# A change to a kernel

A Trainium2 kernel in raw Bass. Each change is traced through the code before it is run; then its result is given, and at the end why.

## The inputs

From the reference program:

~~~python
D_MODEL = 1024
BATCH = 1
SEQ = 512
DEPTH = 2
DEC_BATCH = 1
DEC_SEQ = 32
PAST_LEN = 256
CHUNK = 64
HEAD_DIM = 64
H_A = 8
H_B = 4
H_C = 16
D_A = H_A * HEAD_DIM
D_B = H_B * 2 * HEAD_DIM
D_C = H_C * HEAD_DIM
IN_AB = 3 * D_A + 3 * D_B
IN_C = 3 * D_C + H_C
A_LEFT_CHUNKS = 8
A_PAST = A_LEFT_CHUNKS * CHUNK
A_BAND = A_PAST + CHUNK
REL_CLIP = 128
D_FF = 2816
N_SUB = 3
MACARON_W = 0.5
Q_BLOCK = 128
EPS = 1e-6
NEG_INF = -1e30
FORGET_BIAS_INIT = 3.0
ATTN_SCALE = HEAD_DIM ** -0.5
kernel_name = 'hybrid_chunk_stream_encoder_step'
_drawn_inputs = setup_inputs
def setup_inputs(seed: int = 0) -> dict:
    key = jax.random.key(seed)
    ks = jax.random.split(key, 32)
    n_even = (DEPTH + 1) // 2
    n_odd = DEPTH // 2
    a_win = min(A_PAST, PAST_LEN)
    def nrm(k, shape, s):
        return jax.random.normal(k, shape, jnp.float32) * s
    return {
        'x_prompt': nrm(ks[0], (BATCH, SEQ, D_MODEL), 1.0),
        'x_sample': nrm(ks[1], (DEC_BATCH, DEC_SEQ, D_MODEL), 1.0),
        'c_prompt': nrm(ks[2], (BATCH, D_MODEL), 1.0),
        'c_sample': nrm(ks[3], (DEC_BATCH, D_MODEL), 1.0),
        'cache_a_k': nrm(ks[4], (n_even, DEC_BATCH, a_win, H_A, HEAD_DIM), 1.0),
        'cache_a_v': nrm(ks[5], (n_even, DEC_BATCH, a_win, H_A, HEAD_DIM), 1.0),
        'cache_b_k': nrm(ks[6], (n_even, DEC_BATCH, PAST_LEN, H_B, 2 * HEAD_DIM), 1.0),
        'cache_b_v': nrm(ks[7], (n_even, DEC_BATCH, PAST_LEN, H_B, 2 * HEAD_DIM), 1.0),
        'cache_c_k': nrm(ks[8], (n_odd, DEC_BATCH, PAST_LEN, H_C, HEAD_DIM), 1.0),
        'cache_c_v': nrm(ks[9], (n_odd, DEC_BATCH, PAST_LEN, H_C, HEAD_DIM), 1.0),
        'cache_c_logf': jax.nn.log_sigmoid(FORGET_BIAS_INIT + nrm(ks[10], (n_odd, DEC_BATCH, PAST_LEN, H_C), 1.0)),
        'w_ada': nrm(ks[11], (DEPTH, D_MODEL, 3 * N_SUB * D_MODEL), 0.1 * D_MODEL ** -0.5),
        'b_ada': nrm(ks[12], (DEPTH, 3 * N_SUB * D_MODEL), 0.02),
        'norm_pre': 1.0 + nrm(ks[13], (DEPTH, N_SUB, D_MODEL), 0.05),
        'norm_post': 1.0 + nrm(ks[14], (DEPTH, N_SUB, D_MODEL), 0.05),
        'ffn_w_gate': nrm(ks[15], (DEPTH, 2, D_MODEL, D_FF), D_MODEL ** -0.5),
        'ffn_w_up': nrm(ks[16], (DEPTH, 2, D_MODEL, D_FF), D_MODEL ** -0.5),
        'ffn_w_down': nrm(ks[17], (DEPTH, 2, D_FF, D_MODEL), D_FF ** -0.5),
        'w_in_ab': nrm(ks[18], (n_even, D_MODEL, IN_AB), D_MODEL ** -0.5),
        'w_out_ab': nrm(ks[19], (n_even, D_A + D_B, D_MODEL), (D_A + D_B) ** -0.5),
        'relpos_a': nrm(ks[20], (n_even, H_A, 2 * REL_CLIP + 1), 0.2),
        'lambda_b': nrm(ks[21], (n_even, 4, HEAD_DIM), 0.1),
        'subln_b': 1.0 + nrm(ks[22], (n_even, 2 * HEAD_DIM), 0.05),
        'w_in_c': nrm(ks[23], (n_odd, D_MODEL, IN_C), D_MODEL ** -0.5),
        'b_f': FORGET_BIAS_INIT + nrm(ks[24], (n_odd, H_C), 0.5),
        'w_out_c': nrm(ks[25], (n_odd, D_C, D_MODEL), D_C ** -0.5),
    }
def setup_inputs(seed=0):
    import zlib
    import numpy as np
    out = dict(_drawn_inputs(seed))
    spreads = {}
    factors = {'relpos_a': 2.927}
    for name, (base, spread) in spreads.items():
        noise = np.random.default_rng([zlib.crc32(name.encode()), seed]).standard_normal(out[name].shape)
        drawn = base * np.exp(spread * noise) if base else spread * noise
        out[name] = __import__('jax').numpy.asarray(drawn.astype(out[name].dtype))
    for name, factor in factors.items():
        out[name] = (out[name] * factor).astype(out[name].dtype)
    return out
~~~

## The kernel

This version passes the check below. Parts that the changes do not touch are left out, as marked.

~~~python
from contextlib import ExitStack
import numpy as np
import concourse.bass as bass
from concourse import mybir
F32 = mybir.dt.float32
F32R = mybir.dt.float32r
I32 = mybir.dt.int32
ALU = mybir.AluOpType
ACT = mybir.ActivationFunctionType
AX = mybir.AxisListType
P = 128
DM = 1024
KT = DM // P
SEQ, DEC, PAST = 512, 32, 256
TOK = SEQ + DEC
HALF = TOK // 2
# ... lines 17 to 19 left out
QT = SEQ // P
D_FF = 2816
FT = D_FF // P
HD = 64
REL = 128
NSUB = 6
# ... lines 26 to 28 left out
PSLOTS = 4
NRAW, NREG = 4, 3
KIND = ["ffn", "ab", "ffn", "ffn", "c", "ffn"]
JOB = 512
JOB_U = 4
JB = JOB // P
# ... lines 35 to 39 left out
HEAD = 3
# ... lines 41 to 44 left out
DCH = ((0, 8), (8, 7), (15, 7))
# ... lines 46 to 52 left out
SCORE_STEPS = {0: 2, 2: 2, 4: 4, 8: 2}
TURN_STEPS = {"a": (4, 8, 12), "c": (4, 8, 12), "b": (5, 9, 13), None: (4, 8, 12)}
# ... lines 55 to 66 stand in the diff
    for first, n in jobs.items():
        if first <= step < first + JOB_U:
            return n, step - first
# ... lines 70 to 72 left out
class Plan:
    def __init__(self):
        self.units = {}
# ... lines 76 to 78 left out
        self.hl_last = {}
        self.splits = 0
        self.steps = 0
        self.regular = 0
        self.done = 0
        self.count = {}
    def load(self, name, tiles, split=True, hl=None, behind=None):
# ... lines 86 to 106 stand in the diff
            self.count[name, a] = self.done
    def after(self, name):
        return self.count[name, 1]
def head_order(kind, j):
    if kind == "ffn":
# ... lines 112 to 121 left out
def head_slots(j):
# ... lines 123 to 127 left out
    last = [("d", j - 1, 7, c) for c in range(3)]
# ... lines 129 to 134 left out
def plan():
# ... lines 136 to 140 left out
    for j, kind in enumerate(KIND):
        apart = head_slots(j)
        if kind == "ffn":
            seq = [(x, j, f) for f in range(FT) for x in "gu"]
            steps = {}
            for f, n in GU_JOBS[j].items():
                for q in range(JOB_U):
# ... lines 148 to 154 stand in the diff
                hl = ("l", c - 1) if m == 6 and c > 0 else None
                s.load(("d", j, m, c), DCH[c][1], hl=hl)
                piece(DN_JOBS[j], i)
            for a in (0, 1):
# ... lines 159 to 164 stand in the diff
            if kind == "c":
                s.load(("f", j), KT, hl=("f", 0))
            for st in range(8):
                for k in range(3):
                    hl, behind = apart.get(("q", j, st, k), (None, None))
# ... lines 170 to 182 left out
def program(nc, ins, outs):
# ... lines 184 to 187 left out
    ws = plan()
    U = ws.units
# ... lines 190 to 217 left out
    with ExitStack() as ctx:
        def sem(name):
            return ctx.enter_context(nc.semaphore(name))
        cursor = [((nc.sbuf_base + 63) // 64) * 64]
        def sb_at(name, shape, dt, offset):
            return nc.alloc_sbuf_tensor_at(name, shape, dt, offset=offset)
        def size(shape):
            return int(np.prod(shape[1:])) * 4
# ... lines 226 to 229 left out
        raw = sb("raw", [P, NRAW, KT, P])
# ... lines 231 to 234 left out
        h_hi = sb("h_hi", [P, KT, TOK], F32R)
        lo_at = cursor[0]
        h_lo = sb("h_lo", [P, KT, TOK], F32R)
# ... lines 238 to 240 left out
        work = sb("work", [P, 2, TOK])
        inv_wide = sb_at("inv_wide", [P, 2, P], F32, work_at)
        sums_at = cursor[0]
        sums = sb("sums", [P, 2, 3, HALF])
# ... lines 245 to 247 left out
        acc = sb("acc", [P, 2, JOB])
# ... lines 249 to 275 left out
        union = cursor[0]
        act_hi = sb("act_hi", [P, FT, TOK], F32R)
        act_lo = sb("act_lo", [P, FT, TOK], F32R)
        end = cursor[0]
        assert end <= nc.sbuf_usable_end, (end, nc.sbuf_usable_end)
        slot_hi = {("r", i): w_hi[:, i] for i in range(NREG)}
        slot_lo = {("r", i): w_lo[:, i] for i in range(NREG)}
        def slots(kind, n, at, cols=P):
            for i in range(n):
                hl = sb_at(f"{kind}_slot{i}", [P, 2, KT, cols], F32R, at + i * size([1, 2, KT, cols]))
                slot_hi[kind, i], slot_lo[kind, i] = hl[:, 0], hl[:, 1]
            return at + n * size([1, 2, KT, cols])
# ... lines 288 to 293 stand in the diff
        for i in range(4):
# ... lines 295 to 300 stand in the diff
            return s if len(s.shape) == 4 else s[:, 0:tiles, :]
# ... lines 302 to 307 stand in the diff
        norm_rows = sb_at("norm_rows", [96, P], F32, rows_at + 512)
        ada_rows = sb_at("ada_rows", [72, 2, P], F32, rows_at + 1024)
        lam_in = sb_at("lam_in", [P, 4, HD], F32, rows_at + 2048)
        rel_in = sb_at("rel_in", [8, 257], F32, rows_at + 3072)
        rel_rev = sb_at("rel_rev", [8, 384], F32, rows_at + 3072 + 1056)
# ... lines 313 to 355 left out
        ps_s = ctx.enter_context(nc.psum_tensor("ps_s", [P, 2, 512], F32))
# ... lines 357 to 360 left out
        def bank(b):
            return lin[:, b, 0:HALF]
        def half(a):
            return slice(a * HALF, (a + 1) * HALF)
# ... lines 365 to 386 left out
        unit_done = sem("unit_done")
        hi_done = sem("hi_done")
        hi_half = sem("hi_half")
        lo_done = sem("lo_done")
# ... lines 391 to 405 left out
        gate_read = sem("gate_read")
        prod_done = sem("prod_done")
        act_hi_done = sem("act_hi_done")
        act_lo_done = sem("act_lo_done")
# ... lines 410 to 423 left out
        x_done_p = sem("x_done_p")
        x_done_v = sem("x_done_v")
# ... lines 426 to 431 stand in the diff
        job_coef = sem("job_coef")
# ... lines 433 to 522 left out
        def stages(emit, kind, after_first=None):
# ... lines 524 to 616 left out
        def gu_items():
            return [(f, (a,)) for a in (0, 1) for f in range(HEAD)] + [(f, (0, 1)) for f in range(HEAD, FT)]
        items_gu = gu_items()
        def item_banks(i):
            f, halves = items_gu[i]
# ... lines 622 to 627 stand in the diff
            f, halves = items_gu[i]
            return pair(int(up)) if len(halves) == 2 else bank(2 * int(up) + i % 2)
        def hidden_work(i):
            f, halves = items_gu[i]
            return two(work[:, f % 2, :]) if len(halves) == 2 else work[:, f % 2, half(halves[0])]
        @block.sync
        def _(sp):
            def slot_free(u):
                if u["prev"] is None:
                    return
                prev = U[u["prev"]]
# ... lines 639 to 645 stand in the diff
                turn[0] += 1
                slot_free(u)
                sp.dma_start(raw[:, u["slot"], 0:u["tiles"], 0:cols], src).then_inc(raw_in[u["slot"]], 16)
            def load_ada():
                while turn[0] < len(ws.order) and ws.order[turn[0]][0] == "ada":
# ... lines 651 to 654 left out
                    sp.dma_start(raw[:, u["slot"], 0:KT, :].rearrange("p (k a) n -> p k (a n)", k=2),
                                 job_d(name[1], name[2])).then_inc(raw_in[u["slot"]], 16)
            turn = [0]
            sp.dma_start(c_rows[0:8, :], c_prompt.rearrange("g (k p) -> (g k) p", p=P)).then_inc(const_in, 16)
            sp.dma_start(c_rows[8:16, :], c_sample.rearrange("g (k p) -> (g k) p", p=P)).then_inc(const_in, 16)
# ... lines 660 to 662 left out
            for l in range(2):
                sp.dma_start(ada_rows[:, l, :], b_ada[l].rearrange("(f p) -> f p", p=P)).then_inc(const_in, 16)
# ... lines 665 to 674 left out
            for j, kind in enumerate(KIND):
                if kind == "ffn":
# ... lines 677 to 686 left out
                    for m, c in down_units():
                        k0, tiles = DCH[c]
                        load(("d", j, m, c), down_d[j][m, :, k0:k0 + tiles, :])
                        load_ada()
                else:
                    if kind == "c":
                        load(("f", j), wfl_d, 16)
                    for st in range(8):
                        t = st // 2 if kind == "ab" else st
                        first = 12 * (st % 2) + t if kind == "ab" else t
# ... lines 697 to 724 left out
        def _(pool):
# ... lines 726 to 812 left out
            def kv(st):
                if st.st < 8:
# ... lines 815 to 819 left out
                    if n == "c":
# ... lines 821 to 824 left out
                        if st.st == 0:
                            for c, landed in ((slice(0, SEQ), dk_in[0]), (slice(SEQ, SEQ + PAST + DEC), dk_rest)):
                                for hh in range(2):
                                    pool.dma_start(dk_b[:, 0, hh, c],
                                                   dec_rows[hh][:, c].broadcast_to([P, c.stop - c.start]))\
                                        .then_inc(landed, 16)
# ... lines 831 to 834 left out
                    pool.wait_ge(tr_out, st.at("tr") + (counts[st.kind][st.st + 1]["tr"] - counts[st.kind][st.st]["tr"]))
                    settle(pool)
# ... lines 837 to 847 stand in the diff
                        last_end(j)
                    continue
                pool.wait_ge(unit_done, ws.after(("d", j - 1, 7, 2)))
# ... lines 851 to 862 left out
        def _(pe):
            steps = [0]
            def out_part(j, m, k):
                u = U["o", j, m]
                if k == 0:
                    pe.wait_ge(lo_done, u["idx"] + 1)
                w_h, w_l = slot_hi[u["hl"]], slot_lo[u["hl"]]
# ... lines 870 to 877 left out
            def chunk(name, halves, out, hi, lo, k0=0, first=True, last=True, gradual=None, mid=None):
# ... lines 879 to 881 left out
                w_h, w_l = slot_hi[u["hl"]], slot_lo[u["hl"]]
                for k in range(u["tiles"]):
# ... lines 884 to 891 left out
                                                 stop=last and k == u["tiles"] - 1 and n == 2)
# ... lines 893 to 895 left out
            def pair_chunk(names, a, outs, gradual, mid):
                units = [U[name] for name in names]
# ... lines 898 to 1006 left out
            def head_bank(j, kind, a, i, name):
                if kind == "ffn":
                    item = HEAD * a + i // 2
                    up = name[0] == "u"
                    base = ITEMS * ffn_index(j)
# ... lines 1012 to 1033 left out
            def head(j, kind):
                names = head_order(kind, j)
                for a in (0, 1):
# ... lines 1037 to 1039 left out
                    for i, name in enumerate(names):
                        if i >= 2:
# ... lines 1042 to 1052 stand in the diff
                        if not up and f in sums_at:
                            turn_job(sums_at[f], j)
            def project(j, kind):
                base = ITEMS * ffn_index(j)
                sums_behind = {f + 4: n for f, n in DN_JOBS[j].items()} if kind == "ffn" else {}
                groups_of = out_order(kind, j)
                for part, group in enumerate(groups_of):
                    for i, (name, halves) in enumerate(group):
# ... lines 1061 to 1065 left out
                        for a in halves:
                            if c == 0:
                                if m >= 2:
                                    pe.wait_ge(sq_done, last_before(j, m - 2, a) + 1)
# ... lines 1070 to 1080 stand in the diff
                                mid[2] = {3 if kind == "ffn" else 2: lambda: spread(j, 0, 2)}
                            else:
                                mid[4] = {0: turn_first}
                            mid = mid.get(i)
                        chunk(name, halves, out, *src, k0=DCH[c][0] if kind == "ffn" else 0, first=c == 0,
                              last=kind != "ffn" or c == len(DCH) - 1, mid=mid)
# ... lines 1087 to 1093 left out
            nc.tensor.transpose(ps_s[:, 0, 16:112], norm_rows[:], ident[0:96, 0:96]).then_inc(const_tr, 1)
            nc.tensor.transpose(ps_s[:, 1, 0:72], ada_rows[:, 0, :], ident[0:72, 0:72])
            nc.tensor.transpose(ps_s[:, 1, 72:144], ada_rows[:, 1, :], ident[0:72, 0:72]).then_inc(const_tr, 1)
# ... lines 1097 to 1351 left out
            last = NSUB - 1
            for n, (src, a, t) in enumerate(nat_turns):
                if n == 0:
                    pe.wait_ge(y_done, last_before(last, 6, 1) + 1)
                elif n == 1:
                    pe.wait_ge(y_norm_v, y_norms(last, 0, KT - 1)[1])
# ... lines 1358 to 1363 left out
                if n == 3:
                    pe.wait_ge(y_done, last_before(last, 7, 1) + 1)
# ... lines 1366 to 1370 left out
        def _(act):
            def split(name):
                u = U[name]
                act.wait_ge(raw_in[u["slot"]], u["landed"])
                if u["hl_prev"] is not None:
# ... lines 1376 to 1383 stand in the diff
                    if u["hl_prev"] is not None:
                        act.wait_ge(unit_done, ws.after(u["hl_prev"]))
                t = slice(4 * part, 4 * part + 4)
                nc.scalar.activation(slot_hi[u["hl"]][:, t, :], raw[:, u["slot"], t, :], ACT.Copy)\
                    .then_inc(hi_done if part else hi_half, 1)
            def take(j, m, a):
                n = last_before(j, m, a)
                i = n - 2 * KT * j
# ... lines 1392 to 1401 stand in the diff
                        act.wait_ge(mean_done, 2 + 2 * j + b + 1)
                    elif q > 0:
                        act.wait_ge(sq_added, adds(j, b, q))
                    dst = square_slot(i)
# ... lines 1406 to 1411 left out
                for g, c, h in cols:
                    k = nc.scalar.activation(y[:, m, c], src[:, h], ACT.Identity,
                                             scale=co_gate[:, j % 2, m, g:g + 1], bias=zero[:, 0:1])
# ... lines 1415 to 1429 left out
            def hidden(j, a, tiles):
                for m in tiles:
                    act.wait_ge(pre_done, 2 * KT * j + KT * a + m + 1)
                    act.wait_ge(job_coef, JOB_POS[6 * j + m // JB] + 1)
# ... lines 1434 to 1437 left out
            def gate(j, i):
                base = ITEMS * ffn_index(j)
                f, halves = items_gu[i]
                act.wait_ge(unit_done, ws.count[("g", j, f), halves[-1]])
                if i >= 2:
                    act.wait_ge(act_lo_done, base + i - 1)
                elif j > 0:
                    act.wait_ge(mean_done, 2 + 2 * j)
                nc.scalar.activation(hidden_work(i), gate_out(i, False), ACT.Silu).then_inc(gate_read, 1)
            def act_part(j, i):
                base = ITEMS * ffn_index(j)
                f, halves = items_gu[i]
                act.wait_ge(prod_done, base + i + 1)
                if j == 0 and f == 8:
# ... lines 1452 to 1457 stand in the diff
                a, t = nat_last[n]
                r = rows(t)
                act.wait_ge(nat_ps, len(nat_first) + turn_of("x", n) + 1)
                nc.scalar.activation(x_nat[0:r, t, a * 512:a * 512 + 512], turn_to(turn_of("x", n))[0:r, :], ACT.Copy)\
                    .then_inc(nat_a, 1)
            def tail_ffn(j):
                take(j, 6, 0)
                if j + 1 == NSUB:
# ... lines 1466 to 1469 left out
                    act.wait_ge(unit_done, ws.count[("d", j, 7, 1), 1])
# ... lines 1471 to 1552 left out
            def head_ffn(j):
# ... lines 1554 to 1567 left out
                for i in range(HEAD, 2 * HEAD):
# ... lines 1569 to 1572 left out
                    if i == HEAD + 2:
                        split(("u", j, HEAD))
                    act_part(j, i)
            def gate_up(j):
# ... lines 1577 to 1586 stand in the diff
                act.wait_ge(pv_done, off["c"]["pv"] + (40 if kind == "c" else 0))
                load_table(2 * j + 1, ACT.Sqrt)
# ... lines 1589 to 1594 left out
            def project_ffn(j):
                names = [("d", j, m, c) for m, c in down_units()]
                load_table(2 * j + 1, ACT.Sqrt)
# ... lines 1598 to 1603 stand in the diff
                tail_ffn(j)
            act.wait_ge(const_tr, 1)
            nc.scalar.activation(silu_c[:].rearrange("p k g -> p g k"),
                                 ps_s[:, 0, 0:16].rearrange("p (g k) -> p g k", g=2), ACT.Silu).then_inc(silu_c_done, 1)
# ... lines 1608 to 1610 left out
            nc.scalar.activation(silu_first[:, 0:2], ps_s[:, 0, 0:16:KT], ACT.Silu).then_inc(silu_c_done, 1)
            act.wait_ge(pool_const, 9)
            for m in range(KT):
                if m in X_ACT:
                    act.wait_ge(xt_ps, m + 1)
                    nc.scalar.activation(x[:, m, :], turned_x0(m), ACT.Copy).then_inc(x_copied_a, 1)
# ... lines 1617 to 1770 left out
            def normed_hi(hd, src, src_dec):
# ... lines 1772 to 1774 left out
                nc.scalar.activation(o_hi[:, 4 + hd, SEQ:TOK], src_dec, ACT.Copy).then_inc(o_hi_done, 1)
            def empty_forget():
                for n, (dst, k) in enumerate(((lf_nat, 0), (dqT, 1))):
                    act.wait_ge(fl_ps, 2 + n)
                    nc.scalar.activation(dst[:, 0:QT, :], ps_s[:, k, 0:64].rearrange("p (t h) -> p t h", h=16),
                                         ACT.Copy).then_inc(fl_act, 1)
                    nc.scalar.activation(dst[0:DEC, QT, :], ps_s[0:DEC, k, 64:80], ACT.Copy).then_inc(fl_act, 1)
# ... lines 1782 to 1792 left out
        def _(dve):
            def split(name):
# ... lines 1795 to 1802 stand in the diff
                    dve.wait_ge(hi_done, u["idx"] + 1)
                else:
# ... lines 1805 to 1807 left out
                i = nc.vector.tensor_tensor(slot_lo[u["hl"]][:, t, :], raw[:, u["slot"], t, :],
                                            slot_hi[u["hl"]][:, t, :].bitcast(F32), ALU.subtract)
                if part:
                    i.then_inc(lo_done, 1)
            coef_n = [0]
            def step(ins):
                ins.then_inc(coef, 1)
                coef_n[0] += 1
                dve.wait_ge(coef, coef_n[0])
            def accumulate(n, k):
                u = U["ada", n, k]
                nth = JOB_POS[n] - len(START)
                if k == 0 and nth > 0:
                    dve.wait_ge(job_summed, JOB_POS[n])
                dve.wait_ge(raw_in[u["slot"]], u["landed"])
# ... lines 1823 to 1838 left out
            def coefs(n):
                j, kind, tiles = coef_of(n)
# ... lines 1841 to 2058 left out
            def head_ffn(j):
# ... lines 2060 to 2095 left out
                split(("u", j, HEAD))
            def gate_up(j):
                head_ffn(j)
# ... lines 2099 to 2114 stand in the diff
            def project_ffn(j):
                names = [("d", j, m, c) for m, c in down_units()]
                held = None
# ... lines 2118 to 2123 stand in the diff
                        held = None
                    p = piece_at(DN_JOBS[j], i)
                    if p is not None:
# ... lines 2127 to 2401 left out
def kernel(**inputs):
# ... lines 2403 to 2406 left out
    for name in _INS:
        a = np.ascontiguousarray(inputs[name])
        arrays[f"in_{name}"] = a
        ins.append(nc.dram_tensor(f"in_{name}", a.shape, mybir.dt.from_np(a.dtype), kind="ExternalInput").ap())
# ... lines 2411 to 2414 left out
~~~

## The check

Each version is built for the chip and then run in the instruction-level simulator with its race detector on. The run must end, and the outputs must be finite and agree with the reference within bounds. A version can fail by a data race, a semaphore race, a deadlock, NaN or inf, wrong values, a read of memory that it has not written, or a refusal by the build. The simulator fills memory that was never written with NaN and refuses most reads of bytes that still belong to an earlier tile.

## Change 1, to the kernel above

~~~diff
--- before.py
+++ after.py
@@ -55,12 +55,19 @@
 GU_JOBS = {0: {f: 4 + i for i, f in enumerate((4, 6, 8, 10, 12, 14, 16, 18))},
            2: {f: 16 + i for i, f in enumerate((4, 7, 10, 13, 16, 19))},
            3: {f: 25 + i for i, f in enumerate((4, 7, 10, 13, 16, 19))},
-           5: {4: 34, 8: 35}}
+           5: {3: 34}}
 DN_JOBS = {0: {4 * i: 12 + i for i in range(4)}, 2: {5 * i: 22 + i for i in range(3)},
-           3: {5 * i: 31 + i for i in range(3)}, 5: {}}
+           3: {5 * i: 31 + i for i in range(3)}, 5: {4: 35}}
+SEVEN = {5: range(6, FT)}
+LATE = (range(12, 17), range(17, FT), ())
+PARTS = ("P1", "P5", "P6", "P3", "P7", "P2", "P4")
 JOB_ORDER = list(START) + list(range(4, NJOB))
 JOB_POS = {n: i for i, n in enumerate(JOB_ORDER)}
 ITEMS = 2 * HEAD + FT - HEAD
+def by_seven(j, f):
+    return f in SEVEN.get(j, ())
+def pair_number(j, f):
+    return sum(len(r) for q, r in SEVEN.items() if q < j) + f - SEVEN[j][0]
 def ffn_index(j):
     return KIND[:j].count("ffn")
 def piece_at(jobs, step):
@@ -86,21 +93,34 @@
         slot = len(self.order) % NRAW
         self.raw_used[slot] += 1
         u = dict(name=name, tiles=tiles, slot=slot, landed=16 * self.raw_used[slot], prev=self.raw_last[slot],
-                 idx=None, hl=None, hl_prev=None, behind=behind, acc=None)
+                 idx=None, hl=None, hl_prev=None, behind=behind, acc=None, free=None)
         self.raw_last[slot] = name
-        if split:
-            u["idx"] = self.splits
-            self.splits += 1
+        if split is None:
+            pass
+        elif split:
             if hl is None:
                 hl = ("r", self.regular % NREG)
                 self.regular += 1
-            u["hl"], u["hl_prev"] = hl, self.hl_last.get(hl)
-            self.hl_last[hl] = name
+            self.give(u, hl)
+            u["free"] = u["idx"]
         else:
             self.steps += 4
             u["acc"] = self.steps
         self.units[name] = u
         self.order.append(name)
+    def give(self, u, hl):
+        u["idx"] = self.splits
+        self.splits += 1
+        u["hl"], u["hl_prev"] = hl, self.hl_last.get(hl)
+        self.hl_last[hl] = u["name"]
+    def sums(self, j, f, v, a, b):
+        g, u = self.units["g", j, f], self.units["u", j, f]
+        for key, raw, hl in (("V", u, v), ("A", u, a), ("B", g, b)):
+            w = dict(name=(key, j, f), slot=raw["slot"], landed=raw["landed"], behind=None, acc=None,
+                     tiles=KT // 2 if key == "V" else KT)
+            self.give(w, hl)
+            self.units[key, j, f] = w
+            raw["free"] = w["idx"]
     def step(self, name, halves):
         self.done += 1
         for a in halves:
@@ -148,7 +168,21 @@
                     steps[2 * f + 1 + q] = (n, q)
             for i, name in enumerate(seq):
                 hl, behind = apart.get(name, (None, None))
-                s.load(name, KT, hl=hl, behind=behind)
+                x, _, f = name
+                if by_seven(j, f):
+                    n = f - SEVEN[j][0]
+                    if n == 0 and x == "g":
+                        spare, a, b = (("r", (s.regular + k) % NREG) for k in range(3))
+                        s.hl_last["b", 0] = ("u", j, f - 1)
+                        other = ("b", 0)
+                    if x == "g":
+                        s.load(name, KT, hl=spare)
+                    else:
+                        s.load(name, KT, split=None)
+                        s.sums(j, f, ("v", n % 2), a, b)
+                        a, b, spare, other = b, a, other, spare
+                else:
+                    s.load(name, KT, hl=hl, behind=behind)
                 if i in steps:
                     s.load(("ada",) + steps[i], KT, split=False)
             for i, (m, c) in enumerate(down_units()):
@@ -159,6 +193,12 @@
                 for name in head_order(kind, j):
                     s.step(name, (a,))
             for f in range(HEAD, FT):
+                if by_seven(j, f):
+                    for part in PARTS:
+                        s.step((part, j, f), (0, 1))
+                    for name, part in (("g", "P2"), ("A", "P7"), ("B", "P3"), ("V", "P4")):
+                        s.count[(name, j, f), 1] = s.count[(part, j, f), 1]
+                    continue
                 for x in "gu":
                     s.step((x, j, f), (0, 1))
         else:
@@ -288,6 +328,10 @@
         assert slots("l", 2, lo_at) <= lo_at + size([1, KT, TOK])
         assert slots("x", 3, union + size([1, FT + 10, TOK])) <= end
         slots("e", 3, union + 2 * size([1, KT, TOK]))
+        for i in range(2):
+            hl = sb_at(f"v_slot{i}", [P, 2, KT // 2, P], F32R, sums_at + i * size([1, 2, KT // 2, P]))
+            slot_hi["v", i], slot_lo["v", i] = hl[:, 0], hl[:, 1]
+        assert 2 * size([1, 2, KT // 2, P]) <= size([1, 2, 3, HALF]) + size([1, TOK])
         slot_hi["f", 0], slot_lo["f", 0] = f_hl[:, 0], f_hl[:, 1]
         def first_half(a, f):
             return a[:, f:f + 4, 0:2 * P].rearrange("p f (h n) -> p f h n", h=2)
@@ -295,6 +339,8 @@
             slot_hi["s", i], slot_lo["s", i] = first_half(act_hi, 3 + 4 * i), first_half(act_lo, 3 + 4 * i)
         for i in range(2):
             slot_hi["m", i], slot_lo["m", i] = first_half(act_hi, 8 * i), first_half(act_hi, 8 * i + 4)
+        slot_hi["b", 0], slot_lo["b", 0] = (
+            h[:, 0:4, HALF:HALF + 2 * P].rearrange("p f (h n) -> p f h n", h=2) for h in (h_hi, h_lo))
         def w_tile(s, k):
             return s[:, k // 2, k % 2, :] if len(s.shape) == 4 else s[:, k, :]
         def w_all(s, tiles):
@@ -302,6 +348,14 @@
         def raw_all(u, s):
             r = raw[:, u["slot"], 0:u["tiles"], 0:s.shape[-1]]
             return r.rearrange("p (f h) n -> p f h n", h=2) if len(s.shape) == 4 else r
+        act_f = sb_at("act_f", [P, FT, TOK], F32, union + size([1, FT, TOK]))
+        t_at = union + size([1, 6, TOK])
+        t_hi, t_lo, t_f = {}, {}, {}
+        for k in range(4):
+            at = t_at + k * size([1, 4, TOK])
+            t_hi[k + 1] = sb_at(f"t_hi{k}", [P, 4, HALF], F32R, at)
+            t_lo[k + 1] = sb_at(f"t_lo{k}", [P, 4, HALF], F32R, at + size([1, 2, TOK]))
+            t_f[k + 1] = sb_at(f"t_f{k}", [P, 4, HALF], F32, at + size([1, 2, TOK]))
         x_nat = sb_at("x_nat", [P, QT + 1, DM], F32, union)
         rows_at = union + size([1, QT + 1, DM])
         c_rows = sb_at("c_rows", [16, P], F32, rows_at)
@@ -426,6 +480,14 @@
         pre_done = sem("pre_done")
         h_hi_done = sem("h_hi_done")
         h_lo_done = sem("h_lo_done")
+        t_step = sem("t_step")
+        t_hi_done = sem("t_hi_done")
+        t_lo_done = sem("t_lo_done")
+        w_summed = sem("w_summed")
+        part_copied = sem("part_copied")
+        gate_summed = sem("gate_summed")
+        late_silu = sem("late_silu")
+        up_summed = sem("up_summed")
         acc_step = sem("acc_step")
         acc_folded = sem("acc_folded")
         job_summed = sem("job_summed")
@@ -622,6 +684,17 @@
             if len(halves) == 2:
                 return (0, 1), (2, 3)
             return (i % 2,) * 2, (2 + i % 2,) * 2
+        T_ORDER = (3, 1, 2, 4)
+        def seven_banks(n):
+            if n % 2 == 0:
+                return bank(0), bank(1), ps_s[:, 0, 0:HALF]
+            return bank(2), bank(3), ps_s[:, 1, 0:HALF]
+        def kept(k):
+            return work[:, k // 2, half(k % 2)]
+        def item_of(f):
+            return HEAD + f
+        def t_of(f):
+            return {0: "P5", 1: "P6", 2: "P7", 3: "P4"}[(f - 6) // 4]
         def columns(halves):
             return slice(halves[0] * HALF, (halves[-1] + 1) * HALF)
         def gate_out(i, up):
@@ -639,7 +712,7 @@
                 if prev["acc"] is not None:
                     sp.wait_ge(acc_step, prev["acc"])
                 else:
-                    sp.wait_ge(lo_done, prev["idx"] + 1)
+                    sp.wait_ge(lo_done, prev["free"] + 1)
             def load(name, src, cols=P):
                 u = U[name]
                 assert ws.order[turn[0]] == name, (ws.order[turn[0]], name)
@@ -837,11 +910,39 @@
                     for src, (dp, ds) in zip((k_nat, v_nat), kv_out[n]):
                         pool.dma_start(dp[st.tile_of(0)], src[:, st.new, 0:QT, :]).then_inc(kv_stored[st.new], 16)
                         pool.dma_start(ds[st.tile_of(0)], src[0:DEC, st.new, QT, :]).then_inc(kv_stored[st.new], 16)
+            t_n = [0]
+            def block_sums(j):
+                pool.wait_ge(h_lo_done, 2 * KT * (j + 1))
+                first, second = slice(0, 4), slice(4, 8)
+                def add(out, left, right, op):
+                    nc.gpsimd.tensor_tensor(out, left, right, op).then_inc(t_step, 1)
+                    t_n[0] += 1
+                    pool.wait_ge(t_step, t_n[0])
+                def part(h, tiles, a):
+                    return h[:, tiles, half(a)].bitcast(F32)
+                for k, tiles in ((3, second), (1, first)):
+                    b = 1
+                    minus = (first, 1) if k == 3 else (first, 0)
+                    add(t_f[k][:], part(h_hi, tiles, b), part(h_hi, *minus), ALU.subtract)
+                    add(t_f[k][:], t_f[k][:], part(h_lo, tiles, b), ALU.add)
+                    add(t_f[k][:], t_f[k][:], part(h_lo, *minus), ALU.subtract)
+                add(t_f[2][:], t_f[3][:], part(h_hi, first, 0), ALU.add)
+                add(t_f[2][:], t_f[2][:], part(h_lo, first, 0), ALU.add)
+                add(t_f[4][:], t_f[2][:], part(h_hi, second, 0), ALU.subtract)
+                add(t_f[4][:], t_f[4][:], part(h_lo, second, 0), ALU.subtract)
+            def up_sums(j):
+                for f in SEVEN[j]:
+                    n = pair_number(j, f)
+                    pool.wait_ge(part_copied, 4 * n + 4)
+                    nc.gpsimd.tensor_tensor(kept(3), kept(3), kept(2), ALU.add).then_inc(up_summed, 1)
             dec_rows = dec_scratch.rearrange("h (o n) -> h o n", o=1)
             pool.wait_ge(rel_done, 2)
             pool.dma_start(rel_rows[:, :], rel_rev[:]).then_inc(rel_dram, 16)
             for j, kind in enumerate(KIND):
                 if kind == "ffn":
+                    if j in SEVEN:
+                        block_sums(j)
+                        up_sums(j)
                     if j + 1 < NSUB:
                         ffn_end(j)
                     else:
@@ -1042,11 +1143,47 @@
                             out = {a: head_bank(j, kind, a, i, name)}
                             chunk(name, (a,), out, h_hi, h_lo,
                                   mid={3: lambda: spread(j - 1, 1, 2)} if a == 0 and i == 2 else None)
+            def part_product(name, unit, kh, out, moving, begins, ready=None):
+                u = U[unit]
+                pe.wait_ge(lo_done, u["idx"] + 1)
+                if ready is not None:
+                    pe.wait_ge(*ready)
+                w_h, w_l = slot_hi[u["hl"]], slot_lo[u["hl"]]
+                hi, lo = moving
+                for k in range(4):
+                    for n, (w, mv) in enumerate(((w_h, hi), (w_h, lo), (w_l, hi))):
+                        m = nc.tensor.matmul(out, w_tile(w, 4 * kh + k), mv[:, k, :], start=begins and k == 0 and n == 0,
+                                             stop=k == 3 and n == 2, skip_group_check=not begins)
+                m.then_inc(unit_done, 1)
+                steps[0] += 1
+                assert ws.count[name, 1] == steps[0], (name, steps[0])
+            def seven_products(j, f, i):
+                n, base = pair_number(j, f), ITEMS * ffn_index(j)
+                x_bank, z_bank, w_bank = seven_banks(n)
+                def of_h(tiles, a):
+                    return h_hi[:, tiles, half(a)], h_lo[:, tiles, half(a)]
+                def of_t(k):
+                    return t_hi[k], t_lo[k]
+                first, second = slice(0, 4), slice(4, 8)
+                if f == SEVEN[j][0]:
+                    pe.wait_ge(t_lo_done, 4 * (n // len(SEVEN[j]) + 1))
+                    pe.wait_ge(gate_read, base + i)
+                pe.wait_ge(prod_done, base + i - 1)
+                part_product(("P1", j, f), ("g", j, f), 0, x_bank, of_h(first, 0), True)
+                part_product(("P5", j, f), ("A", j, f), 1, z_bank, of_t(1), True)
+                part_product(("P6", j, f), ("B", j, f), 0, x_bank, of_t(2), False, (part_copied, 4 * n + 1))
+                part_product(("P3", j, f), ("B", j, f), 1, z_bank, of_h(second, 1), False, (part_copied, 4 * n + 2))
+                part_product(("P7", j, f), ("A", j, f), 0, x_bank, of_t(3), False, (part_copied, 4 * n + 3))
+                part_product(("P2", j, f), ("g", j, f), 1, w_bank, of_h(second, 0), True)
+                part_product(("P4", j, f), ("V", j, f), 0, x_bank, of_t(4), False, (part_copied, 4 * n + 4))
             def gate_up(j):
                 base = ITEMS * ffn_index(j)
                 sums_at = {f + 2: n for f, n in GU_JOBS[j].items()}
                 for i in range(2 * HEAD, ITEMS):
                     f = items_gu[i][0]
+                    if by_seven(j, f):
+                        seven_products(j, f, i)
+                        continue
                     for up, name in enumerate((("g", j, f), ("u", j, f))):
                         pe.wait_ge(prod_done if up else gate_read, base + i)
                         chunk(name, (0, 1), {a: lin[:, item_banks(i)[up][a], 0:HALF] for a in (0, 1)}, h_hi, h_lo)
@@ -1070,11 +1207,16 @@
                                     pe.wait_ge(y_done, last_before(j, m - 2, a) + 1)
                                 elif kind == "ffn":
                                     pe.wait_ge(prod_done if m else gate_read, base + ITEMS)
-                        if kind == "ffn" and m == 0:
+                                    if j in SEVEN:
+                                        pe.wait_ge(prod_done, base + ITEMS - 1)
+                        if kind == "ffn" and m == 0 and j not in SEVEN:
                             pe.wait_ge(act_lo_done, base + HEAD + sum(DCH[c]))
                         out = {a: bank(2 * (m % 2) + a) for a in halves}
                         src = (act_hi, act_lo) if kind == "ffn" else (o_hi, o_lo)
                         mid = None
+                        if kind == "ffn" and m == 0 and j in SEVEN:
+                            mid = {k: lambda at=base + item_of(DCH[c][0] + k) + 1: pe.wait_ge(act_lo_done, at)
+                                   for k in range(DCH[c][1])}
                         if part == 2:
                             mid = {1: {3: lambda: spread(j, 0, 1)}}
                             if j + 1 < NSUB:
@@ -1376,8 +1518,11 @@
                     act.wait_ge(unit_done, ws.after(u["hl_prev"]))
                 if u["behind"] is not None:
                     act.wait_ge(unit_done, ws.count[u["behind"]])
+                if name[0] in "AB":
+                    act.wait_ge(w_summed, 4 * pair_number(*name[1:]) + (2 if name[0] == "A" else 4))
                 dst = slot_hi[u["hl"]]
-                nc.scalar.activation(w_all(dst, u["tiles"]), raw_all(u, dst), ACT.Copy).then_inc(hi_done, 1)
+                src = raw[:, u["slot"], 4:8, :] if name[0] == "V" else raw_all(u, dst)
+                nc.scalar.activation(w_all(dst, u["tiles"]), src, ACT.Copy).then_inc(hi_done, 1)
             def half_split(u, part):
                 if part == 0:
                     act.wait_ge(raw_in[u["slot"]], u["landed"])
@@ -1392,10 +1537,11 @@
                 act.wait_ge(unit_done, ws.count[item_unit(j, m), a])
                 src = bank(2 * (m % 2) + a)
                 gated = j + 1 < NSUB
+                if m % JB == 0:
+                    act.wait_ge(job_coef, JOB_POS[6 * j + 4 + m // JB] + 1)
                 if m == 0:
                     act.wait_ge(mean_done, 2 + 2 * j)
                     dst = sums[:, a, 0:2, :]
-                    act.wait_ge(job_coef, JOB_POS[6 * j + 5] + 1)
                 else:
                     q, b = slot_before(j, a, m)
                     if q in APART[KIND[j]]:
@@ -1452,6 +1598,55 @@
                     act.wait_ge(rel_dram, 32)
                 nc.scalar.activation(act_hi[:, f, columns(halves)], work[:, f % 2, columns(halves)], ACT.Copy)\
                     .then_inc(act_hi_done, 1)
+            def block_highs(j, ks):
+                n = len([q for q in SEVEN if q < j])
+                for k in ks:
+                    act.wait_ge(t_step, 10 * n + {3: 7, 1: 6, 2: 9, 4: 10}[k])
+                    nc.scalar.activation(t_hi[k][:], t_f[k][:], ACT.Copy, scale=-1.0 if k < 3 else 1.0)\
+                        .then_inc(t_hi_done, 1)
+            def late_high(j, f):
+                act.wait_ge(prod_done, ITEMS * ffn_index(j) + item_of(f) + 1)
+                act.wait_ge(unit_done, ws.count[(t_of(f), j, FT - 1), 1])
+                nc.scalar.activation(act_hi[:, f, :], act_f[:, f, :], ACT.Copy).then_inc(act_hi_done, 1)
+            def seven_item(j, f, i):
+                n, base = pair_number(j, f), ITEMS * ffn_index(j)
+                x_bank, z_bank, _ = seven_banks(n)
+                first, last = f == SEVEN[j][0], f == FT - 1
+                def keep(part, src, dst):
+                    act.wait_ge(unit_done, ws.count[(part, j, f), 1])
+                    nc.scalar.activation(kept(dst), src, ACT.Copy).then_inc(part_copied, 1)
+                if first:
+                    act.wait_ge(act_lo_done, base + i - 1)
+                else:
+                    act.wait_ge(prod_done, base + i)
+                keep("P1", x_bank, 0)
+                if first:
+                    split(("g", j, f + 1))
+                if last:
+                    split(("d", j, 0, 0))
+                else:
+                    split(("V", j, f + 1))
+                if first:
+                    act.wait_ge(act_lo_done, base + i)
+                keep("P5", z_bank, 3)
+                keep("P6", x_bank, 1)
+                if last:
+                    for q in range(6, 9):
+                        late_high(j, q)
+                else:
+                    split(("A", j, f + 1))
+                act.wait_ge(gate_summed, 2 * n + 1)
+                nc.scalar.activation(kept(1), kept(1), ACT.Silu).then_inc(late_silu, 1)
+                keep("P7", x_bank, 2)
+                if last:
+                    for q in range(9, 12):
+                        late_high(j, q)
+                else:
+                    split(("B", j, f + 1))
+                act.wait_ge(gate_summed, 2 * n + 2)
+                nc.scalar.activation(kept(0), kept(0), ACT.Silu).then_inc(gate_read, 1)
+                if f + 2 < FT:
+                    split(("g", j, f + 2))
             def load_table(n, func):
                 nc.scalar.activation(warm[:, n:n + 1], eps[:, 0:1], func)
             def turned_x(n):
@@ -1577,10 +1772,21 @@
                 head_ffn(j)
                 for i in range(2 * HEAD, ITEMS):
                     f = items_gu[i][0]
+                    if by_seven(j, f):
+                        seven_item(j, f, i)
+                        continue
                     if f > HEAD:
                         split(("u", j, f))
                     gate(j, i)
-                    split(("g", j, f + 1) if f + 1 < FT else ("d", j, 0, 0))
+                    if by_seven(j, f + 2):
+                        block_highs(j, T_ORDER[0:2])
+                    if by_seven(j, f + 1):
+                        block_highs(j, T_ORDER[2:4])
+                        for key in "gVA":
+                            split((key, j, f + 1))
+                        split(("B", j, f + 1))
+                    else:
+                        split(("g", j, f + 1) if f + 1 < FT else ("d", j, 0, 0))
                     act_part(j, i)
             def project_mixer(j, kind):
                 act.wait_ge(s_ps, off["c"]["s"] * (1 if kind == "ab" else 2))
@@ -1598,6 +1804,9 @@
                 for i, (m, c) in enumerate(down_units()):
                     if i + 1 < len(names):
                         split(names[i + 1])
+                    if j in SEVEN and m == 0:
+                        for f in LATE[c]:
+                            late_high(j, f)
                     if c == 2 and m < 6:
                         take(j, m, 0)
                         take(j, m, 1)
@@ -1795,8 +2004,63 @@
                 u = U[name]
                 dve.wait_ge(hi_done, u["idx"] + 1)
                 w_h, w_l = slot_hi[u["hl"]], slot_lo[u["hl"]]
-                nc.vector.tensor_tensor(w_all(w_l, u["tiles"]), raw_all(u, w_l),
+                src = raw[:, u["slot"], 4:8, :] if name[0] == "V" else raw_all(u, w_l)
+                nc.vector.tensor_tensor(w_all(w_l, u["tiles"]), src,
                                         w_all(w_h, u["tiles"]).bitcast(F32), ALU.subtract).then_inc(lo_done, 1)
+            def weight_sums(j, f):
+                g, u = (raw[:, U[x, j, f]["slot"], :, :] for x in "gu")
+                g1, g2, u1, u2 = g[:, 0:4, :], g[:, 4:8, :], u[:, 0:4, :], u[:, 4:8, :]
+                done = 4 * pair_number(j, f)
+                dve.wait_ge(lo_done, U["V", j, f]["idx"] + 1)
+                nc.vector.tensor_tensor(u2, u1, u2, ALU.add).then_inc(w_summed, 1)
+                dve.wait_ge(w_summed, done + 1)
+                nc.vector.tensor_tensor(u1, g1, u1, ALU.add).then_inc(w_summed, 1)
+                dve.wait_ge(w_summed, done + 2)
+                nc.vector.tensor_tensor(g1, u2, g1, ALU.add).then_inc(w_summed, 1)
+                dve.wait_ge(w_summed, done + 3)
+                nc.vector.tensor_tensor(g2, g1, g2, ALU.add).then_inc(w_summed, 1)
+            def block_lows(j, ks):
+                n = len([q for q in SEVEN if q < j])
+                for k in ks:
+                    dve.wait_ge(t_hi_done, 4 * n + T_ORDER.index(k) + 1)
+                    nc.vector.scalar_tensor_tensor(t_lo[k][:], t_f[k][:], -1.0 if k < 3 else 1.0, t_hi[k][:].bitcast(F32),
+                                                   ALU.mult, ALU.subtract).then_inc(t_lo_done, 1)
+            def late_low(j, f):
+                dve.wait_ge(act_hi_done, ITEMS * ffn_index(j) + item_of(f) + 1)
+                nc.vector.tensor_tensor(act_lo[:, f, :], act_f[:, f, :], act_hi[:, f, :].bitcast(F32), ALU.subtract)\
+                    .then_inc(act_lo_done, 1)
+            def seven_item(j, f, i):
+                n, base = pair_number(j, f), ITEMS * ffn_index(j)
+                x_bank, z_bank, w_bank = seven_banks(n)
+                last = f == FT - 1
+                if not last:
+                    split(("g", j, f + 1))
+                    split(("V", j, f + 1))
+                    weight_sums(j, f + 1)
+                else:
+                    split(("d", j, 0, 0))
+                dve.wait_ge(unit_done, ws.count[("P3", j, f), 1])
+                dve.wait_ge(part_copied, 4 * n + 3)
+                nc.vector.tensor_tensor(kept(1), kept(1), z_bank, ALU.add).then_inc(gate_summed, 1)
+                if last:
+                    for q in range(6, 9):
+                        late_low(j, q)
+                else:
+                    split(("A", j, f + 1))
+                dve.wait_ge(unit_done, ws.count[("P2", j, f), 1])
+                nc.vector.tensor_tensor(kept(0), kept(0), w_bank, ALU.add).then_inc(gate_summed, 1)
+                dve.wait_ge(late_silu, n + 1)
+                dve.wait_ge(up_summed, n + 1)
+                nc.vector.scalar_tensor_tensor(act_f[:, f, half(1)], kept(1), -1.0, kept(3), ALU.mult, ALU.mult)
+                if last:
+                    for q in range(9, 12):
+                        late_low(j, q)
+                else:
+                    split(("B", j, f + 1))
+                dve.wait_ge(gate_read, base + i + 1)
+                dve.wait_ge(unit_done, ws.count[("P4", j, f), 1])
+                nc.vector.scalar_tensor_tensor(act_f[:, f, half(0)], kept(0), -1.0, x_bank, ALU.mult, ALU.mult)\
+                    .then_inc(prod_done, 1)
             halves_split = [0]
             def half_split(u, part):
                 if part:
@@ -2099,16 +2363,30 @@
                 jobs = {2 * f: n for f, n in GU_JOBS[j].items()}
                 for i in range(2 * HEAD, ITEMS):
                     f = items_gu[i][0]
+                    if by_seven(j, f):
+                        seven_item(j, f, i)
+                        continue
                     if f > HEAD:
                         split(("u", j, f))
                     p = piece_at(jobs, 2 * f)
                     if p is not None:
                         accumulate(*p)
-                    split(("g", j, f + 1) if f + 1 < FT else ("d", j, 0, 0))
+                    if by_seven(j, f + 2):
+                        block_lows(j, T_ORDER[0:2])
+                    if by_seven(j, f + 1):
+                        block_lows(j, T_ORDER[2:4])
+                        split(("g", j, f + 1))
+                        split(("V", j, f + 1))
+                        weight_sums(j, f + 1)
+                        split(("A", j, f + 1))
+                    else:
+                        split(("g", j, f + 1) if f + 1 < FT else ("d", j, 0, 0))
                     p = piece_at(jobs, 2 * f + 1)
                     if p is not None:
                         accumulate(*p)
                     product(j, i)
+                    if by_seven(j, f + 1):
+                        split(("B", j, f + 1))
                     act_low(j, i)
                     if f - 2 in GU_JOBS[j]:
                         coefs(GU_JOBS[j][f - 2])
@@ -2118,6 +2396,9 @@
                 for i, (m, c) in enumerate(down_units()):
                     if i + 1 < len(names):
                         split(names[i + 1])
+                    if j in SEVEN and m == 0:
+                        for f in LATE[c]:
+                            late_low(j, f)
                     if held is not None:
                         add_squares(j, held, 0)
                         add_squares(j, held, 1)
~~~

### Trace

1. Hunks in order.
- Constants: `GU_JOBS`/`DN_JOBS` for layer 5; new `SEVEN = {5: range(6, FT)}`, `LATE`, `PARTS`, `by_seven`, `pair_number`.
- Plan: `free`, `give`, `sums` (units V, A, B), seven steps per f, aliased counts.
- Slots: `v` on `sums_at`; `b` in `h_hi`/`h_lo` tiles 0-3, half 1.
- SBUF views: `act_f` on act_lo; `t_hi`, `t_lo`, `t_f` on act_hi tiles 6-21, with `t_lo` and `t_f` at one address.
- Eight semaphores. Banks x, z, w (w in `ps_s`). `kept` on `work`.
- SP: waits `free`.
- Pool: `block_sums`, `up_sums`.
- PE: `part_product`, `seven_products`, waits before the down projection.
- ACT: split sources, moved `job_coef` wait, `block_highs`, `late_high`, `seven_item`, calls in `gate_up` and the projection.
- DVE: the matching lows, `weight_sums`, `seven_item`, calls in `gate_up` and the projection.

2. Do the seven products give gate and up? Weights become A = [g1+u1, u1+u2], B = [g1+u1+u2, g1+g2+u1+u2], V = u2. With a11, a12, a21, a22 for h, T1 = a11-a12, T2 = -(a22-a12+a11), T3 = a22-a12, T4 = a22-a12+a11-a21. This is the Winograd form with the up weights negated. C11 = P1+P2, C12 = P1+P6+P5+P3, and both up halves come out negated. The `-1.0` in the final products undoes that, so the algebra holds.

3. Is the plan's numbering consistent? n=0: g in r0, A in r1, B in r2 (relative). n=1: g in b, A in r2, B in r1. n=2: g in r0 again. A(f+1) waits for P3 of f, and B(f+1) waits for P7 of f. After n=15 the first down unit takes r0, last read by P2 of f=20. Split order g, V, A, B matches `idx` on ACT and DVE. Raw u is freed by A and raw g by B, after both low parts. This closes.

4. PSUM, f=6 (i=9): `pe.wait_ge(gate_read, base + i)` frees banks 0 and 1. f=7 waits `prod_done` base+9, so f=5's up banks 2 and 3 are read. f=8 waits base+10, so f=6 is finished. P6, P3, P7 and P4 wait `part_copied` 1, 2, 3, 4, so no copy overlaps a write in x or z. Only P1, P5 and P2 start a bank. Whether `coefs(34)` still reads a `ps_s` bank at P2 of f=6 depends on lines left out.

5. `kept` at f=6: ACT waits `act_lo_done` base+8 before kept(0) and base+9 before kept(3), which frees both rows of `work`. Later items wait `prod_done` base+i. Pool's add waits four copies, and DVE waits `late_silu` and `up_summed`. The interlock also progresses: ACT's A split needs P3, which needs only two copies already made.

6. T sums on Pool: `t_step` reaches 3 for T3, 6 for T1, 8 for T2, 10 for T4. Step 7 is the read of `t_f[3]`, step 9 that of `t_f[2]`. The thresholds 7, 6, 9, 10 in `block_highs` let the highs start only when Pool no longer needs a source. The low overwrites its source in place, since `t_lo` and `t_f` share `at + size([1, 2, TOK])`. It follows that each high and each low may run only once per layer.

7. Is each run once? Run ACT's `gate_up` by hand, starting at i = 6:
- f=3: `by_seven(5, 5)` false, no call.
- f=4: `by_seven(5, 6)` true, so `block_highs(j, T_ORDER[0:2])` issues T3 and T1; `t_hi_done` 1, 2.
- f=5: `if by_seven(j, f + 2)` asks about 7, which is in `range(6, 22)`, so T3 and T1 are issued again; `t_hi_done` 3, 4. Then `by_seven(j, f + 1)` issues T2 and T4; `t_hi_done` 5, 6.
- f=6 on: `continue` after `seven_item`.

The condition is true on two trips, not one. DVE's `gate_up` has the same condition, so its lows for T3 and T1 repeat as well.

8. Does a wait order the repeats? DVE waits `4 * n + T_ORDER.index(k) + 1`: 1 for T3, 2 for T1, 3 for T2, 4 for T4, with n = 0. At f=5 the repeated T3 low waits for 1, a value reached on the f=4 trip. ACT's repeated high at f=5 writes `t_hi[3]` and reads `t_f[3]`. DVE's repeated low reads `t_hi[3]` and writes `t_lo[3]`, the bytes of `t_f[3]`. `split(("u", j, 5))` comes before both. DVE may reach the low as soon as that split is over and `t_hi_done` is 2. ACT reaches the high after `gate(j, i)`, with only `t_step` 7 to wait for, long met. Neither waits for the other's second access.

9. Could an intervening wait close it? The f=4 lows are ordered before ACT's second highs, because `act_part` for f=4 waits for `prod_done`, issued after those lows. On the f=5 trip, DVE's first printed wait on a later ACT instruction is `split(("g", j, f + 1))`, after all four lows. ACT's waits before its highs are `raw_in`, `unit_done`, `act_lo_done` base+7 and `t_step`, none behind DVE's f=5 lows. The engines are independent queues, so the T3 and T1 accesses are unordered.

10. The damage spreads. The T2 low waits for 3, which the repeated T3 high supplies, so DVE may read `t_hi[2]` before ACT writes it. T4 waits for 4, supplied by the repeated T1 high, with the same effect. PE waits `t_lo_done` 4, reached after the repeated lows of T3 and T1, so P6 and P4 are not held for the lows of T2 and T4. Even a lucky schedule gives wrong values: the second high of T3 rounds the residual left in `t_f[3]`, and the original value is gone.

11. Remaining places. The last item's `late_high` waits for the last use of the T block under each tile (6-9 P5, 10-13 P6, 14-17 P7, 18-21 P4). Tiles 12-21 follow in `LATE` before PE needs them. Where `mid` sits inside `chunk`, what follows `sums`, and whether head weights of layer 5 lie in the `s` slots under the T area all rest on lines left out. New operands are legal: Pool touches SBUF only, and each DVE instruction has at most one PSUM input.

12. Weighing. The repeat of T3 and T1 at f=5 happens on every schedule, and its accesses are unordered between ACT and DVE. The wrong values would only show at the end, so the race detector should meet the fault first. No build rule or deadlock appears ahead of it. The forecast is a data race on the T blocks.

Verdict before the run: it fails with a data race (chance of passing: 4 in 100).

### Result

The version read memory that it had not written, or went out of bounds.

~~~text
RuntimeError: Attempt to read data for sbuf tensor t_f2_110 (id: 67) accessed memory that's potentially conflicting with
  - t_lo2_109 (line 263, 
~~~

## Trying a fix

Step 7 found it: `t_f2_110` is `t_f[3]`, `t_lo2_109` is `t_lo[3]` at its address, and the refused read is likely the repeated T3 high. Id 67 belongs to `t_f2_110`, line 263 to `t_lo2_109`, where the message is cut. Both engines need one issue.

~~~diff
--- before.py
+++ after.py
@@ -1779,5 +1779,5 @@
                         split(("u", j, f))
                     gate(j, i)
-                    if by_seven(j, f + 2):
+                    if by_seven(j, f + 2) and not by_seven(j, f + 1):
                         block_highs(j, T_ORDER[0:2])
                     if by_seven(j, f + 1):
@@ -2372,5 +2372,5 @@
                     if p is not None:
                         accumulate(*p)
-                    if by_seven(j, f + 2):
+                    if by_seven(j, f + 2) and not by_seven(j, f + 1):
                         block_lows(j, T_ORDER[0:2])
                     if by_seven(j, f + 1):
~~~

The added term holds only at f=4, so T3 and T1 run there and T2 and T4 at f=5. `t_hi_done` and `t_lo_done` then end at 4, matching the waits on DVE and PE, and each source is read before its in-place low. The patch takes no space and adds no wait. The risk is a hidden later fault: `coefs(34)` against `ps_s`, or slots whose users are left out. A pass is likelier than not. Chance of passing: 77 in 100.

The patched version passed the check.

The run confirms that single highs and lows for T3 and T1 pass; it tested neither hunk alone and was not on a chip. The patch cures the fault and gives up nothing of the change. "The added term holds only at f=4" is false: it also holds at f=3, and only the joined condition singles out f=4. The `coefs(34)` and slot risks were guesses at left-out lines.

## Why change 1 failed

The deciding rule is the check's: most reads of bytes that still belong to an earlier tile are refused, this one among them. ACT's repeated high and DVE's repeated low both read `t_f[3]`; which came first is not named. The T views and their conversions are new in the change, so no earlier order protected them.

By the code a chip would be harmed too (not run): the repeat rounds a residual in place of T3 and T1.

The trace in hindsight. Steps 6, 7 and 8 reached the real cause. Step 12 went wrong: "the race detector should meet the fault first". It weighed wrong values, a build refusal and a deadlock against the race, and never tried the check's rule on reads of bytes belonging to an earlier tile. Step 6 already had the fact needed: "`t_lo` and `t_f` share `at + size([1, 2, TOK])`".

Step 9 had shown the f=4 lows ordered before ACT's second highs, and DVE reaches its own repeated lows later in its queue. So the f=4 write through `t_lo[3]` always precedes a repeated read through `t_f[3]`, and the refusal is certain on every schedule. The unordered pairs of step 8 arise only among the f=5 accesses themselves. A fault that is certain should have ranked above a race that needs those accesses to be reached.

Step 9 leaves out two waits: ahead of `split(("g", j, f + 1))`, the T2 low waits for `t_hi_done` 3 and the T4 low for 4, which step 10 itself attributes to the repeated T3 and T1 highs. Those waits come after the repeated lows of T3 and T1, so these stay unordered.

Step 10 is right that DVE may read `t_hi[2]` and `t_hi[4]` too early, but wrong that P6 and P4 are not held for the lows of T2 and T4. `part_product` waits for `lo_done` of g, A, B or V at f=6, and DVE raises those counts only after all its lows, in queue order. The patched version has four increments each of `t_hi_done` and `t_lo_done`, so the early lows of step 10 are gone from it.

To carry over. Where one buffer is viewed under two names and converted in place, count on which loop trips the conversion runs: a membership test such as `f + 2` in a range stays true after the first hit. A repeated read through the old name, ordered after the write through the new one and with no new write through the old name in between, is in most cases refused by the ownership check, so weigh that before a race.
